# A change to a kernel

A Trainium2 kernel in Tile for eight cores. Each change is traced through the code before it is run; then its result is given, and at the end why.

## The inputs

From the reference program:

~~~python
D_MODEL = 1024
BATCH = 1
SEQ = 512
DEPTH = 1
DA_HEADS = 8
DA_DK = 64
DA_DV = 2 * DA_DK
Q_BLOCK = 128
ML_HEADS = 4
ML_DK = 128
ML_DV = 256
ML_CHUNK = 128
CONV_K = 4
PEER_HEADS = 8
PEER_TOPK = 16
N_KEYS = 128
N_EXPERTS = N_KEYS * N_KEYS
PEER_DKEY = 128
PEER_CHUNK = 128
DA_QK_W = DA_HEADS * 2 * DA_DK
DA_V_W = DA_HEADS * DA_DV
ML_QK_W = ML_HEADS * ML_DK
ML_V_W = ML_HEADS * ML_DV
IN_SIZES = (DA_QK_W, DA_QK_W, DA_V_W, ML_QK_W, ML_QK_W, ML_V_W, ML_V_W,
            ML_HEADS, ML_HEADS, D_MODEL, D_MODEL)
IN_W = sum(IN_SIZES)
ALPHA = (2 * DEPTH) ** 0.25
BETA = (8 * DEPTH) ** -0.25
LN_EPS = 1e-5
kernel_name = "hybrid_diffattn_mlstm_peer_deepnorm_adaln"
~~~

The reference program's inputs, by name, type and shape, before any split over the cores:

~~~text
x: bfloat16 [1, 512, 1024]
c: bfloat16 [1, 1024]
w_ada: bfloat16 [1, 1024, 6144]
b_ada: bfloat16 [1, 6144]
w_in: bfloat16 [1, 1024, 8200]
b_if: bfloat16 [1, 2, 4]
conv_w: bfloat16 [1, 4, 1024]
conv_b: bfloat16 [1, 1024]
da_lambda: bfloat16 [1, 4, 64]
da_subln_g: bfloat16 [1, 128]
ml_norm_g: bfloat16 [1, 1024]
w_br_attn: bfloat16 [1, 1024, 1024]
w_br_mlstm: bfloat16 [1, 1024, 1024]
w_out: bfloat16 [1, 1024, 1024]
ln1_g: bfloat16 [1, 1024]
ln1_b: bfloat16 [1, 1024]
peer_wq: bfloat16 [1, 1024, 1024]
peer_keys: bfloat16 [1, 2, 128, 64]
peer_u: bfloat16 [1, 16384, 1024]
peer_v: bfloat16 [1, 16384, 1024]
ln2_g: bfloat16 [1, 1024]
ln2_b: bfloat16 [1, 1024]
~~~

## The kernel

This version passes the check below. Parts that the changes do not touch are left out, as marked.

~~~python
import math
import numpy as np
import ml_dtypes
import concourse.bass as bass
from concourse import mybir
F32 = mybir.dt.float32
BF = mybir.dt.bfloat16
U32 = mybir.dt.uint32
A = mybir.ActivationFunctionType
O = mybir.AluOpType
X = mybir.AxisListType.X
DBG = None
T = 512
D = 1024
G8 = [list(range(8))]
AX = ("core_a", "core_b", "hbm")
ALPHA = 2.0 ** 0.25
EPS = 1e-5
NEG = -1.0e30
OFF = dict(daq=0, dak=1024, dav=2048, mlq=3072, mlk=3584, mlv=4096, mlo=5120,
           mli=6144, mlf=6148, ga=6152, gm=7176)
def input_shard_spec():
    return {
        "peer_u": (None, AX, None),
        "peer_v": (None, AX, None),
    }
def _consts():
    i = np.arange(128)
    eye = np.eye(128, dtype=np.float32)
# ... lines 30 to 39 left out
CAND = [(0, 16), (1, 8), (2, 5), (3, 4), (4, 3), (5, 2), (6, 2), (7, 2)] + [(j, 1) for j in range(8, 16)]
def kernel(tc, ins, outs):
    nc = tc.nc
    V, S, P, PE = nc.vector, nc.scalar, nc.gpsimd, nc.tensor
    out = outs[0]
    def dump(name, ap):
        if DBG is None:
            return
        t = nc.dram_tensor("dbg_" + name, list(ap.shape), ap.dtype)
        nc.sync.dma_start(t[tuple(slice(None) for _ in ap.shape)], ap)
        DBG["dbg_" + name] = 1
# ... lines 51 to 54 left out
    pid = nc.sync.partition_id()
    head = pid // 2
    other = pid + 1 - (pid % 2) * 2
    mm_i = [0]
    SYNC = mybir.DependencyInfo(mybir.DependencyClass.Sync, mybir.DependencyReason.DATA)
    bulk = []
    def load(dst, src, lag=4):
        d = nc.sync.dma_start(out=dst, in_=src)
        if len(bulk) >= lag:
            tc.add_manual_dep(d.ins, bulk[-lag].ins.name, SYNC, reason="bound the queue")
        bulk.append(d)
    def evac(dst, src):
        mm_i[0] += 1
        if mm_i[0] % 2:
            S.copy(dst, src)
        else:
            V.tensor_copy(dst, src)
    def gather(dst, src, pat="R p f -> S p R f"):
        with tc.collective(replica_groups=G8, shared_outs=[dst], sems=1) as cc:
            (recv,) = cc.sems
            inc = cc.remote_dma_broadcast_einops(dst, src, remote_sem=recv, repeat=pat)
            cc.wait_inc(recv, inc, acquire=[dst])
    def a2a(dst, src, pat="R P S F -> S P R F"):
        with tc.collective(replica_groups=G8, shared_outs=[dst], sems=1) as cc:
            (recv,) = cc.sems
            inc = cc.remote_dma_broadcast_einops(dst, src, remote_sem=recv, rearrange=pat)
            cc.wait_inc(recv, inc, acquire=[dst])
    with (
        tc.sbuf_pool(name="keep", bufs=1) as kp,
        tc.sbuf_pool(name="w16p", bufs=4) as w16p,
        tc.psum_pool(name="psm", bufs=4) as psm,
        tc.psum_pool(name="pst", bufs=2) as pst,
        tc.psum_pool(name="pss", bufs=2) as pss,
        tc.tile_pool(name="drm", bufs=1, space=bass.MemoryType.DRAM) as drm,
    ):
        def mm_t(bf=False):
            return psm.tile([128, 1024], BF, name="mm") if bf else psm.tile([128, 512], F32, name="mm")
        def tr_t():
            return pst.tile([128, 1024], BF, name="tr")
        def sm_t():
            return pss.tile([128, 512], F32, name="sm")
        cb = kp.tile([128, 384], BF, name="cb")
        cf = kp.tile([128, 384], F32, name="cf")
        cint = kp.tile([128, 178], U32, name="cint")
        cvec = kp.tile([128, 8], BF, name="cvec")
        onesb = kp.tile([1, 512], BF, name="onesb")
        negb = kp.tile([1, 128], BF, name="negb")
        onesf = kp.tile([128, 128], F32, name="onesf")
        mhalf = kp.tile([128, 8], F32, name="mhalf")
# ... lines 104 to 108 left out
        V.memset(mhalf[:], -0.5)
        ident, maskN, maskT = (cb[:, i * 128:(i + 1) * 128] for i in range(3))
        identf, triu, pairf = (cf[:, i * 128:(i + 1) * 128] for i in range(3))
        iota7 = cint[:, 0:128]
        code50 = cint[:, 128:178]
        def rsqrt(dst, src):
            P.tensor_tensor(dst, src, mhalf[0:src.shape[0], 0:src.shape[1]], op=O.pow)
        with tc.sbuf_pool(name="ph1", bufs=1) as p1, tc.sbuf_pool(name="ph1b", bufs=2) as p1b:
            wada_src = ins["w_ada"][0].rearrange("(p k) n -> p k n", p=128)
            wada1 = p1.tile([128, 8, 256], BF, name="wada1")
            nc.sync.dma_start(out=wada1[:], in_=wada_src[:, :, bass.ds(pid * 256, 256)])
            bada = p1.tile([6, 128], BF, name="bada")
            nc.sync.dma_start(out=bada[0:2, :], in_=ins["b_ada"][0, bass.ds(pid * 256, 256)].rearrange("(j p) -> j p", p=128))
            nc.sync.dma_start(out=bada[2:6, :], in_=ins["b_ada"][0, bass.ds(pid * 512 + 2048, 512)].rearrange("(j p) -> j p", p=128))
            xs = p1.tile([128, 4, D], BF, name="xs")
            for tb in range(4):
                nc.sync.dma_start(out=xs[:, tb], in_=ins["x"][0, tb * 128:(tb + 1) * 128, :])
            nc.scalar.dma_start(out=cf[:], in_=cf_d[:, :])
            win = ins["w_in"][0].rearrange("(k p) n -> p k n", p=128)
            wn = p1.tile([128, 8, 386], BF, name="wn")
            load(wn[:, :, 0:128], win[:, :, bass.ds(pid * 128 + OFF["mlv"], 128)])
            load(wn[:, :, 128:256], win[:, :, bass.ds(other * 128 + OFF["mlv"], 128)])
            load(wn[:, :, 256:384], win[:, :, bass.ds(pid * 128 + OFF["dav"], 128)])
            with nc.allow_non_contiguous_dma(reason="gate columns"):
                load(wn[:, :, 384:385], win[:, :, bass.ds(head + OFF["mli"], 1)])
                load(wn[:, :, 385:386], win[:, :, bass.ds(head + OFF["mlf"], 1)])
            wt = {}
            def load_w(nm, idx):
                wt[nm] = p1.tile([128, 8, 128], BF, name="w_" + nm)
                load(wt[nm][:], win[:, :, bass.ds(idx * 128 + OFF[nm], 128)])
            load_w("daq", pid)
            load_w("dak", pid)
            cwr = p1.tile([4, 256], BF, name="cwr")
            load(cwr[:, 0:128], ins["conv_w"][0, :, bass.ds(head * 128, 128)])
            load(cwr[:, 128:256], ins["conv_w"][0, :, bass.ds(head * 128 + 512, 128)])
            cbr = p1.tile([1, 256], BF, name="cbr")
            load(cbr[:, 0:128], ins["conv_b"][:, bass.ds(head * 128, 128)])
            load(cbr[:, 128:256], ins["conv_b"][:, bass.ds(head * 128 + 512, 128)])
            bif = p1.tile([128, 2], BF, name="bif")
            load(bif[:, 0:1], ins["b_if"][0, 0:1, bass.ds(head, 1)].partition_broadcast(128))
            load(bif[:, 1:2], ins["b_if"][0, 1:2, bass.ds(head, 1)].partition_broadcast(128))
            lamt = p1.tile([128, 256], BF, name="lamt")
            load(lamt[:], ins["da_lambda"][0].rearrange("a b -> (a b)").partition_broadcast(128))
            grow = p1.tile([2, 128], BF, name="grow")
# ... lines 153 to 159 left out
            cf32 = p1.tile([128, 8], F32, name="cf32")
            th = p1.tile([128, 8], F32, name="cth")
# ... lines 162 to 165 left out
            shl = p1.tile([128, 8, 2], BF, name="shl")
            V.tensor_copy(shl[:, :, 0], th[:])
            V.tensor_sub(shl[:, :, 1], th[:], shl[:, :, 0])
            def ada(w, nj, j0, nm):
                modp = sm_t()
                for j in range(nj):
                    for k in range(8):
                        PE.matmul(modp[:, 2 * j:2 * j + 2], lhsT=w[:, k, j * 128:(j + 1) * 128], rhs=shl[:, k, :],
                                  start=(k == 0), stop=(k == 7))
                PE.matmul(modp[:, 16:16 + nj], lhsT=bada[:], rhs=ident[0:6, j0:j0 + nj], start=True, stop=True)
                modc = p1.tile([128, nj], F32, name=nm + "c")
                mv = modp[:, 0:2 * nj].rearrange("p (j h) -> p j h", h=2)
                V.reduce_sum(modc[:], mv, axis=X)
                V.tensor_add(modc[:], modc[:], modp[:, 16:16 + nj])
                modall = kp.tile([128, 8, nj], F32, name=nm)
                gather(modall[:], modc[:])
                return modall[:].rearrange("p r j -> p (r j)")
            mod1 = ada(wada1, 2, 0, "mod1")
            sc1p = kp.tile([128, 8], F32, name="sc1p")
            V.tensor_scalar_add(sc1p[:], mod1[:, 8:16], 1.0)
            xh = xs
            for tb in range(4):
                st = p1b.tile([128, 2, 6], F32, name="st")
                for hh in range(2):
                    V.bn_stats(st[:, hh, :], xs[:, tb, hh * 512:(hh + 1) * 512])
                ag = p1b.tile([128, 2], F32, name="ag")
                V.bn_aggr(ag[:], st[:].rearrange("p a b -> p (a b)"))
                rs = p1b.tile([128, 1], F32, name="rs")
# ... lines 194 to 196 left out
            hT = p1.tile([128, 8, T], BF, name="hT")
# ... lines 198 to 205 left out
            for k in range(8):
# ... lines 207 to 209 left out
                else:
                    V.tensor_scalar(hT[:, k, :], src, sc1p[:, k:k + 1], mod1[:, k:k + 1], op0=O.mult, op1=O.add)
            wada2 = p1.tile([128, 8, 512], BF, name="xs")
            for hh in range(2):
                load(wada2[:, hh * 4:(hh + 1) * 4], wada_src[:, hh * 4:(hh + 1) * 4, bass.ds(pid * 512 + 2048, 512)])
            cw_ps = sm_t()
            PE.matmul(cw_ps[:, 0:4], lhsT=cwr[:, 0:128], rhs=ident[0:4, 0:4], start=True, stop=True)
            PE.matmul(cw_ps[:, 4:8], lhsT=cwr[:, 128:256], rhs=ident[0:4, 0:4], start=True, stop=True)
            PE.matmul(cw_ps[:, 8:10], lhsT=grow[:], rhs=ident[0:2, 0:2], start=True, stop=True)
            cwc = p1.tile([128, 10], F32, name="cwc")
            V.tensor_copy(cwc[:], cw_ps[:, 0:10])
            gml = p1.tile([128, 2], F32, name="gml")
            V.tensor_scalar_mul(gml[:, 0:1], cwc[:, 8:9], 0.5)
            V.tensor_scalar_mul(gml[:, 1:2], cwc[:, 9:10], 0.8)
            dg = p1.tile([128, 8, 128], BF, name="dg")
            for j in range(8):
                V.tensor_scalar_mul(dg[:, j, :], ident, cwc[:, j:j + 1])
            biff = p1.tile([128, 2], F32, name="biff")
            V.tensor_copy(biff[:], bif[:])
            lp = p1.tile([128, 2], F32, name="lp")
            ljunk = p1.tile([128, 2, 64], F32, name="ljunk")
# ... lines 231 to 233 left out
            nlam = p1.tile([128, 1], F32, name="nlam")
            lpe = p1.tile([128, 2], F32, name="lpe")
            S.activation(lpe[:], lp[:], A.Exp)
            V.scalar_tensor_tensor(nlam[:], lpe[:, 1:2], -0.2, lpe[:, 0:1], op0=O.add, op1=O.subtract)
            def zT(nm):
                ps = mm_t()
                for k in range(8):
                    PE.matmul(ps[:], lhsT=wt[nm][:, k, :], rhs=hT[:, k, :], start=(k == 0), stop=(k == 7))
                return ps
            vml = p1.tile([128, 4, 257], BF, name="vml")
            vda = p1.tile([128, 4, 128], BF, name="vda")
            gif = p1.tile([128, 2, 4], F32, name="gif")
            V.memset(vml[:, :, 256:257], 1.0)
            for tb in range(4):
                ps = mm_t()
                for k in range(8):
                    PE.matmul(ps[:, 0:386], lhsT=hT[:, k, tb * 128:(tb + 1) * 128], rhs=wn[:, k, :], start=(k == 0), stop=(k == 7))
                V.tensor_add(gif[:, :, tb], ps[:, 384:386], biff[:])
                S.copy(vml[:, tb, 0:256], ps[:, 0:256])
                V.tensor_copy(vda[:, tb, :], ps[:, 256:384])
            gi, gf = gif[:, 0, :], gif[:, 1, :]
            ab = p1.tile([128, 4], F32, name="ab")
# ... lines 256 to 258 left out
            lf = p1.tile([128, 4], F32, name="lf")
            V.scalar_tensor_tensor(lf[:], gf, 0.0, ab[:], op0=O.min, op1=O.subtract)
            ex = p1.tile([128, 4], F32, name="ex")
# ... lines 262 to 266 left out
            cc_ = p1.tile([128, 4], F32, name="cc_")
            V.tensor_sub(cc_[:], gi, cum[:, 0:4])
            crow = sm_t()
            for tb in range(4):
                PE.matmul(crow[0:1, tb * 128:(tb + 1) * 128], lhsT=cc_[:, tb:tb + 1], rhs=identf, start=True, stop=True)
            crs = p1.tile([1, 512], F32, name="crs")
            S.copy(crs[:], crow[0:1, :])
            Mr = p1.tile([1, 512], F32, name="Mr")
            V.tensor_tensor_scan(Mr[:], crs[:], crs[:], 0.0, op0=O.max, op1=O.max)
            Mhl = p1.tile([1, 2, 512], BF, name="Mhl")
            V.tensor_copy(Mhl[:, 0, :], Mr[:])
            V.tensor_sub(Mhl[:, 1, :], Mr[:], Mhl[:, 0, :])
            bsb = p1.tile([128, 4], F32, name="bsb")
            V.tensor_sub(bsb[:], gi, cc_[:])
            qT = p1.tile([128, 512], BF, name="qT")
            kT = p1.tile([128, 512], BF, name="kT")
# ... lines 283 to 286 left out
            yaT = p1.tile([128, 8, 64], BF, name="yaT")
            ymT = p1.tile([128, 8, 64], BF, name="ymT")
            ssq = p1.tile([128, 8], F32, name="ssq")
            s0s = p1.tile([128, 4], F32, name="s0s")
            oda = sm_t()
            for qb in range(4):
                n = 128 * (qb + 1)
                pr, sm1 = [], None
                for m in range(2):
# ... lines 296 to 298 left out
                    mx = p1b.tile([128, 1], F32, name=f"mx{m}")
                    V.tensor_reduce(mx[:], sc[:, 0:n], axis=X, op=O.max, negate=True)
                    p = p1b.tile([128, 512], F32, name=f"p{m}")
                    if m == 0:
                        acc = s0s[:, qb:qb + 1]
                    else:
                        sm1 = p1b.tile([128, 1], F32, name="sm1")
# ... lines 306 to 310 left out
                a = p1b.tile([128, 512], BF, name="a")
# ... lines 312 to 315 left out
                aT = p1b.tile([128, 512], BF, name="aT")
# ... lines 317 to 319 left out
                junk = p1b.tile([128, 256], BF, name="junk")
                S.activation(junk[:, 0:128], oda[:, qb * 128:(qb + 1) * 128], A.Square, accum_out=ssq[:, qb:qb + 1])
            qkT = {}
            for nm, ci in [("mlq", 0), ("mlk", 1)]:
                ps = zT(nm)
                pre = p1.tile([128, 515], BF, name="pre_" + nm)
                V.memset(pre[:, 0:3], 0.0)
# ... lines 327 to 331 left out
                tq = p1b.tile([128, 512], F32, name="E")
                S.activation(tq[:], cv[:], A.Tanh, scale=0.5)
                qkT[nm] = p1.tile([128, 512], BF, name="T_" + nm)
# ... lines 335 to 344 left out
            emt = p1.tile([128, 4], F32, name="emt")
            V.tensor_add(emt[:], bsb[:], cum[:, 8:12])
            S.activation(emt[:], emt[:], A.Exp, scale=-1.0)
            PT = p1.tile([128, 4, 512], BF, name="PT")
            for j in range(4):
                E = p1b.tile([128, 512], F32, name="E")
# ... lines 351 to 357 left out
            sa = p1.tile([128, 4], F32, name="sa")
# ... lines 359 to 363 left out
            for qb in range(4):
                yb = p1b.tile([128, 128], BF, name="yb")
                V.tensor_scalar_mul(yb[:], oda[:, qb * 128:(qb + 1) * 128], sa[:, qb:qb + 1])
                PE.transpose(tp[:, qb * 128:(qb + 1) * 128], yb[:], ident)
            V.tensor_scalar_mul(yaT[:].rearrange("p s t -> p (s t)"), tp[:, 0:512], gml[:, 1:2])
            yaall = kp.tile([128, 8, 64], BF, name="yaall")
            a2a(yaall[:], yaT[:])
            ps = zT("mlo")
            to = p1.tile([128, 512], BF, name="to")
            S.activation(to[:], ps[:], A.Tanh, scale=0.5)
            sgo = p1.tile([128, 512], BF, name="sgo")
            V.tensor_scalar(sgo[:], to[:], 1.0, gml[:, 0:1], op0=O.add, op1=O.mult)
            gates = p1.tile([128, 8, 2, 64], BF, name="gates")
            for i, nm in enumerate(["ga", "gm"]):
                ps = zT(nm)
                S.activation(gates[:, :, i, :], ps[:].rearrange("p (s t) -> p s t", s=8), A.Tanh, scale=0.5)
            nums = []
            nq = p1.tile([128, 4], F32, name="nq")
            for tb in range(4):
                nu = mm_t()
                for j in range(tb + 1):
                    PE.matmul(nu[:, 0:257], lhsT=PT[:, j, tb * 128:(tb + 1) * 128], rhs=vml[:, j, :], start=(j == 0), stop=(j == tb))
                nums.append(nu)
                junk = p1b.tile([128, 256], BF, name="junk")
# ... lines 388 to 396 left out
            for tb in range(4):
                yb = p1b.tile([128, 128], BF, name="yb")
                V.tensor_scalar_mul(yb[:], nums[tb][:, 0:128], nq[:, tb:tb + 1])
                PE.transpose(tp[:, tb * 128:(tb + 1) * 128], yb[:], ident)
            V.tensor_mul(ymT[:].rearrange("p s t -> p (s t)"), tp[:, 0:512], sgo[:])
            ymall = kp.tile([128, 8, 64], BF, name="ymall")
            a2a(ymall[:], ymT[:])
            gall = kp.tile([128, 8, 2, 64], BF, name="gall")
            a2a(gall[:].rearrange("p r a t -> p r (a t)"), gates[:].rearrange("p s a t -> p s (a t)"))
            mod2 = ada(wada2, 4, 2, "mod2")
            mrow_ps = sm_t()
            PE.matmul(mrow_ps[0:32, 0:128], lhsT=mod2, rhs=identf, start=True, stop=True)
            mrow = p1.tile([32, 128], F32, name="mrow")
            S.copy(mrow[:], mrow_ps[0:32, 0:128])
            mrow_d = drm.tile([32, 128], F32, name="mrow_d")
            nc.sync.dma_start(out=mrow_d[:], in_=mrow[:])
            rows = kp.tile([128, 4, 512], F32, name="rows")
            mrow_f = mrow_d[:].rearrange("(q d) c -> q (d c)", q=4)
            for dh in range(2):
                for q in range(4):
                    nc.sync.dma_start(out=rows[dh * 64:(dh + 1) * 64, q, :],
                                      in_=mrow_f[q, dh * 512:(dh + 1) * 512].partition_broadcast(64))
            wD = {}
            names = ["w_br_attn", "w_br_mlstm", "w_out", "peer_wq"]
            uT = kp.tile([128, 16, 8, 128], BF, name="uT")
            for q4 in range(4):
                for e in range(q4 * 4, q4 * 4 + 4):
                    un = p1.tile([128, D], BF, name="un", bufs=3)
                    load(un[:], ins["peer_u"][0, e * 128:(e + 1) * 128, :])
                    tp = tr_t()
                    for k in range(8):
                        PE.transpose(tp[:, k * 128:(k + 1) * 128], un[:, k * 128:(k + 1) * 128], ident)
                    evac(uT[:, e].rearrange("p k e -> p (k e)"), tp[:])
                nm = names[q4]
                wD[nm] = w16p.tile([128, 8, D], BF, name="w16")
                src = ins[nm][0].rearrange("(k p) n -> p k n", p=128)
                for hh in range(8):
                    load(wD[nm][:, hh:hh + 1], src[:, hh:hh + 1])
        with tc.sbuf_pool(name="ph2", bufs=1, reuse_waits="tile") as p2, tc.sbuf_pool(name="ph2b", bufs=4, reuse_waits="tile") as p2b:
            xres = p2.tile([128, 512], BF, name="xres")
            lnr = p2.tile([128, 4, 512], BF, name="lnr")
            for dh in range(2):
                load(xres[dh * 64:(dh + 1) * 64, :], ins["x"][0, bass.ds(pid * 64, 64), dh * 512:(dh + 1) * 512])
                for i, nm in enumerate(["ln1_g", "ln1_b", "ln2_g", "ln2_b"]):
                    load(lnr[dh * 64:(dh + 1) * 64, i, :], ins[nm][0, dh * 512:(dh + 1) * 512].partition_broadcast(64))
            kn = p2.tile([128, 2, 64], BF, name="kn")
            load(kn[:], ins["peer_keys"][0].rearrange("a n d -> n a d"))
            def proj(w, act):
                ps = mm_t()
                for j in range(8):
                    for r in range(8):
                        PE.matmul(ps[:, j * 64:(j + 1) * 64], lhsT=w[:, r, j * 128:(j + 1) * 128], rhs=act[:, r, :], start=(r == 0), stop=(r == 7))
                return ps
            sc2b = p2.tile([128, 512], F32, name="sc2b")
            gt1h = p2.tile([128, 512], F32, name="gt1h")
# ... lines 452 to 454 left out
            ya_ = p2.tile([128, 8, 64], F32, name="ya_")
            V.scalar_tensor_tensor(ya_[:], gall[:, :, 0, :], 1.0, pa[:].rearrange("p (j t) -> p j t", j=8), op0=O.add, op1=O.mult)
            pm = proj(wD["w_br_mlstm"], ymall)
            ym_ = p2.tile([128, 8, 64], F32, name="ym_")
            V.scalar_tensor_tensor(ym_[:], gall[:, :, 1, :], 1.0, pm[:].rearrange("p (j t) -> p j t", j=8), op0=O.add, op1=O.mult)
            yT = p2.tile([128, 8, 64], BF, name="yT")
            V.tensor_add(yT[:], ya_[:], ym_[:])
            po = mm_t()
            for dh in range(2):
                for k in range(8):
                    PE.matmul(po[dh * 64:(dh + 1) * 64, :], lhsT=yT[:, k, :], rhs=wD["w_out"][:, k, dh * 512:(dh + 1) * 512], start=(k == 0), stop=(k == 7))
            def lnorm(dst, src, nm, g, b):
                st = p2.tile([128, 6], F32, name=nm + "st")
                V.bn_stats(st[:], src)
                ag = p2.tile([128, 2], F32, name=nm + "ag")
                V.bn_aggr(ag[:], st[:])
                V.scalar_tensor_tensor(ag[:, 1:2], ag[:, 0:1], ag[:, 0:1], ag[:, 1:2], op0=O.mult, op1=O.add)
                pp = sm_t()
                PE.matmul(pp[:, 0:2], lhsT=pairf, rhs=ag[:], start=True, stop=True)
                mu = p2.tile([128, 2], F32, name=nm + "mu")
                V.tensor_copy(mu[:], pp[:, 0:2])
                var = p2.tile([128, 1], F32, name=nm + "var")
                V.scalar_tensor_tensor(var[:], mu[:, 0:1], mu[:, 0:1], mu[:, 1:2], op0=O.mult, op1=O.subtract)
                V.tensor_scalar(var[:], var[:], -1.0, EPS, op0=O.mult, op1=O.add)
                rsqrt(var[:], var[:])
                V.scalar_tensor_tensor(src, src, mu[:, 0:1], g, op0=O.subtract, op1=O.mult)
                V.scalar_tensor_tensor(dst, src, var[:], b, op0=O.mult, op1=O.add)
            u1 = p2.tile([128, 512], F32, name="u1")
            V.tensor_mul(u1[:], po[:], gt1h[:])
            V.scalar_tensor_tensor(u1[:], xres[:], ALPHA, u1[:], op0=O.mult, op1=O.add)
            x1 = p2.tile([128, 512], F32, name="x1")
            lnorm(x1[:], u1[:], "l1", lnr[:, 0, :], lnr[:, 1, :])
            h2f = p2.tile([128, 512], F32, name="h2f")
            S.copy(h2f[:], x1[:])
            h2 = p2.tile([128, 512], BF, name="h2")
            lnorm(h2[:], h2f[:], "l2", sc2b[:], rows[:, 1, :])
            tp = tr_t()
            for j in range(4):
                PE.transpose(tp[:, j * 128:(j + 1) * 128], h2[:, j * 128:(j + 1) * 128], ident)
            h2T = p2.tile([128, 4, 2, 64], BF, name="h2T")
            V.tensor_copy(h2T[:].rearrange("p j d t -> p (j d t)"), tp[:, 0:512])
            h2all = p2.tile([128, 8, 512], BF, name="h2all")
            gather(h2all[:], h2T[:].rearrange("p j d t -> p (j d t)"))
            h2v = h2all[:].rearrange("p r (j d t) -> p r j d t", j=4, d=2)
            dump("x1", x1[:])
            dump("h2", h2[:])
            keysT = p2.tile([128, 128], BF, name="keysT")
            tp = tr_t()
            PE.transpose(tp[:, 0:128], kn[:].rearrange("n a d -> n (a d)"), ident)
            V.tensor_copy(keysT[:], tp[:, 0:128])
            irep = p2.tile([128, 128, 16], BF, name="irep")
            P.iota(irep[:], pattern=[[1, 128], [0, 16]], base=0, channel_multiplier=0, allow_small_or_imprecise_dtypes=True)
            j16 = p2b.tile([128, 16, 128], BF, name="t4k")
# ... lines 508 to 513 left out
            qpT = p2.tile([128, 8, 64], BF, name="qpT")
            S.copy(qpT[:].rearrange("p h t -> p (h t)"), pq[:])
            ss = p2.tile([128, 2, 4, 128], U32, name="ss")
            sv = p2.tile([128, 2, 4, 16], F32, name="sv")
# ... lines 518 to 530 left out
            siu = p2.tile([128, 2, 4, 16], U32, name="siu")
            V.tensor_scalar(siu[:], sv[:].bitcast(U32), 127, None, op0=O.bitwise_and)
            sirep = p2b.tile([128, 16, 8, 16], BF, name="t4k")
            S.copy(sirep[:], siu[:].rearrange("p a g j -> p j (a g)").unsqueeze(3).to_broadcast([128, 16, 8, 16]))
            cand = p2.tile([128, 4, 50], F32, name="cand")
# ... lines 536 to 544 left out
            cv = p2.tile([128, 4, 16], F32, name="cv")
# ... lines 546 to 550 left out
            ef = p2.tile([128, 4, 16], F32, name="ef")
            V.tensor_tensor(ef[:], cv[:], cv[:, :, 0:1].to_broadcast([128, 4, 16]), op=O.subtract)
            S.activation(ef[:], ef[:], A.Exp)
            jj = p2.tile([128, 2, 4, 16], U32, name="jj")
            V.tensor_scalar(jj[:, 0], cv[:].bitcast(U32), 255, 4, op0=O.bitwise_and, op1=O.logical_shift_right)
            V.tensor_scalar(jj[:, 1], cv[:].bitcast(U32), 15, None, op0=O.bitwise_and)
            jf = p2.tile([128, 128], BF, name="jf")
            V.tensor_copy(jf[:], jj[:].rearrange("p i g k -> p (i g k)"))
            eq = p2b.tile([128, 16, 128], BF, name="t4k")
# ... lines 560 to 563 left out
            vals = p2.tile([128, 192], BF, name="vals")
            V.tensor_tensor(vals[:, 0:128], eq[:, 0], eq[:, 1], op=O.add)
            es = p2.tile([128, 4], F32, name="es")
            V.reduce_sum(es[:], ef[:], axis=X)
            V.reciprocal(es[:], es[:])
            V.tensor_tensor(vals[:, 128:192].rearrange("p (g k) -> p g k", g=4), ef[:], es[:].unsqueeze(2).to_broadcast([128, 4, 16]), op=O.mult)
            dump("vals", vals[:])
            vsel = p2.tile([128, 3, 64], BF, name="vsel")
            for hh in range(2):
                vps = sm_t()
                for q in range(3):
                    PE.matmul(vps[hh * 64:(hh + 1) * 64, q * 64:(q + 1) * 64],
                              lhsT=vals[hh * 64:(hh + 1) * 64, q * 64:(q + 1) * 64],
                              rhs=ident[hh * 64:(hh + 1) * 64, hh * 64:(hh + 1) * 64], start=True, stop=True)
                V.tensor_copy(vsel[hh * 64:(hh + 1) * 64].rearrange("p q t -> p (q t)"), vps[hh * 64:(hh + 1) * 64, 0:192])
            gsend = [w16p.tile([128, 8, 16, 64], BF, name="w16")[:].rearrange("p s e t -> p (s e t)").rearrange("p (h s e t) -> p h s e t", h=2, s=8, e=16)][0]
            grecv = [w16p.tile([128, 8, 16, 64], BF, name="w16")[:].rearrange("p s e t -> p (s e t)").rearrange("p (h s e t) -> p h s e t", h=2, s=8, e=16)][0]
            for q in range(4):
                oa = p2b.tile([128, 128, 16], BF, name="t4k")
                ob = p2b.tile([128, 128, 16], BF, name="t4k")
                tsl = slice(q * 16, (q + 1) * 16)
                V.tensor_tensor(ob[:], irep[:], vsel[:, 1, tsl].unsqueeze(1).to_broadcast([128, 128, 16]), op=O.is_equal)
                V.tensor_tensor(ob[:], ob[:], vsel[:, 2, tsl].unsqueeze(1).to_broadcast([128, 128, 16]), op=O.mult)
                V.tensor_tensor(oa[:], irep[:], vsel[:, 0, tsl].unsqueeze(1).to_broadcast([128, 128, 16]), op=O.is_equal)
                for t4 in range(4):
# ... lines 589 to 593 left out
                    dst = gsend[:, h].rearrange("p s e t -> p (s e) t")[:, :, tq0:tq0 + 4]
                    S.copy(dst, gp[:].rearrange("p (t i) -> p i t", t=4))
                if q % 2 == 1:
                    h = q // 2
                    a2a(grecv[:, h].rearrange("p r e t -> p r (e t)"), gsend[:, h].rearrange("p s e t -> p s (e t)"))
            actT = w16p.tile([128, 16, 512], BF, name="w16")
            for e in range(16):
                ps = mm_t()
                for kk in range(8):
                    dh, j = kk // 4, kk % 4
                    PE.matmul(ps[:], lhsT=uT[:, e, kk, :], rhs=h2v[:, :, j, dh, :], start=(kk == 0), stop=(kk == 7))
                S.activation(actT[:, e, :], ps[:], A.Gelu)
            vt = p2.tile([128, 16, D], BF, name="vt")
            vsrc = ins["peer_v"][0].rearrange("(e p) d -> p e d", p=128)
            for q in range(16):
                load(vt[:, q:q + 1], vsrc[:, q:q + 1])
            wTt = w16p.tile([128, 16, 512], BF, name="w16")
            for h in range(2):
# ... lines 612 to 616 left out
            NP = 4
            yfb = w16p.tile([128, 2, NP, 8, 2, 64], BF, name="w16")
            yfT = [yfb[:, 0, i] for i in range(NP)]
            yfr = [yfb[:, 1, i] for i in range(NP)]
            for c in range(8):
                ps = mm_t()
                cc8 = (c % 2) * 4 + c // 2
                for e in range(16):
                    PE.matmul(ps[:], lhsT=vt[:, e, cc8 * 128:(cc8 + 1) * 128], rhs=wTt[:, e, :], start=(e == 0), stop=(e == 15))
                evac(yfT[c // 2][:, :, c % 2, :], ps[:].rearrange("p (s t) -> p s t", s=8))
                if c % 2 == 1:
# ... lines 628 to 634 left out
            o1 = p2.tile([128, 512], F32, name="ya_")
            V.tensor_mul(o1[:], yp[:], rows[:, 3, :])
            V.scalar_tensor_tensor(o1[:], x1[:], ALPHA, o1[:], op0=O.mult, op1=O.add)
            ob_ = p2.tile([128, 512], BF, name="ob_")
            lnorm(ob_[:], o1[:], "l3", lnr[:, 2, :], lnr[:, 3, :])
            oall = p2.tile([128, 8, 512], BF, name="h2all")
            gather(oall[:], ob_[:], "R p f -> S p R f")
            for dh in range(2):
                nc.sync.dma_start(out=out[0].rearrange("(r t) d -> t r d", r=8)[:, :, dh * 512:(dh + 1) * 512], in_=oall[dh * 64:(dh + 1) * 64])
~~~

## The check

Each version is built for the chip and then run in the instruction-level simulator with its race detector on. The run must end, and the outputs must be finite and agree with the reference within bounds. A version can fail by a data race, a semaphore race, a deadlock, NaN or inf, wrong values, a read of memory that it has not written, or a refusal by the build. The simulator fills memory that was never written with NaN and refuses most reads of bytes that still belong to an earlier tile. Tile gives a tile its slot at its first write; tiles of one tag take their slots in the order in which the code first writes them, while other ready work may be reordered; a deadlock over slots is found when the kernel is built.

## Change 1, to the kernel above

~~~diff
--- before.py
+++ after.py
@@ -69,16 +69,21 @@
             S.copy(dst, src)
         else:
             V.tensor_copy(dst, src)
+    cur = {}
+    def open_cc(dsts):
+        cur["ctx"] = tc.collective(replica_groups=G8, shared_outs=dsts, sems=len(dsts))
+        cur["cc"] = cur["ctx"].__enter__()
+        cur["sems"] = list(cur["cc"].sems)
+    def close_cc():
+        cur["ctx"].__exit__(None, None, None)
     def gather(dst, src, pat="R p f -> S p R f"):
-        with tc.collective(replica_groups=G8, shared_outs=[dst], sems=1) as cc:
-            (recv,) = cc.sems
-            inc = cc.remote_dma_broadcast_einops(dst, src, remote_sem=recv, repeat=pat)
-            cc.wait_inc(recv, inc, acquire=[dst])
+        cc, recv = cur["cc"], cur["sems"].pop(0)
+        inc = cc.remote_dma_broadcast_einops(dst, src, remote_sem=recv, repeat=pat)
+        cc.wait_inc(recv, inc, acquire=[dst])
     def a2a(dst, src, pat="R P S F -> S P R F"):
-        with tc.collective(replica_groups=G8, shared_outs=[dst], sems=1) as cc:
-            (recv,) = cc.sems
-            inc = cc.remote_dma_broadcast_einops(dst, src, remote_sem=recv, rearrange=pat)
-            cc.wait_inc(recv, inc, acquire=[dst])
+        cc, recv = cur["cc"], cur["sems"].pop(0)
+        inc = cc.remote_dma_broadcast_einops(dst, src, remote_sem=recv, rearrange=pat)
+        cc.wait_inc(recv, inc, acquire=[dst])
     with (
         tc.sbuf_pool(name="keep", bufs=1) as kp,
         tc.sbuf_pool(name="w16p", bufs=4) as w16p,
@@ -111,6 +116,10 @@
         identf, triu, pairf = (cf[:, i * 128:(i + 1) * 128] for i in range(3))
         iota7 = cint[:, 0:128]
         code50 = cint[:, 128:178]
+        xres = kp.tile([128, 512], BF, name="xres")
+        lnr = kp.tile([128, 4, 512], BF, name="lnr")
+        kn = kp.tile([128, 2, 64], BF, name="kn")
+        uT = kp.tile([128, 16, 8, 128], BF, name="uT")
         def rsqrt(dst, src):
             P.tensor_tensor(dst, src, mhalf[0:src.shape[0], 0:src.shape[1]], op=O.pow)
         with tc.sbuf_pool(name="ph1", bufs=1) as p1, tc.sbuf_pool(name="ph1b", bufs=2) as p1b:
@@ -125,13 +134,15 @@
                 nc.sync.dma_start(out=xs[:, tb], in_=ins["x"][0, tb * 128:(tb + 1) * 128, :])
             nc.scalar.dma_start(out=cf[:], in_=cf_d[:, :])
             win = ins["w_in"][0].rearrange("(k p) n -> p k n", p=128)
-            wn = p1.tile([128, 8, 386], BF, name="wn")
+            wn_ = p1.tile([128, 3, D], BF, name="wn")
+            wnb = p1.tile([128, 8, 2], BF, name="wnb")
+            wn = wn_[:].rearrange("p a d -> p (a d)").rearrange("p (k c) -> p k c", k=8)
             load(wn[:, :, 0:128], win[:, :, bass.ds(pid * 128 + OFF["mlv"], 128)])
             load(wn[:, :, 128:256], win[:, :, bass.ds(other * 128 + OFF["mlv"], 128)])
             load(wn[:, :, 256:384], win[:, :, bass.ds(pid * 128 + OFF["dav"], 128)])
             with nc.allow_non_contiguous_dma(reason="gate columns"):
-                load(wn[:, :, 384:385], win[:, :, bass.ds(head + OFF["mli"], 1)])
-                load(wn[:, :, 385:386], win[:, :, bass.ds(head + OFF["mlf"], 1)])
+                load(wnb[:, :, 0:1], win[:, :, bass.ds(head + OFF["mli"], 1)])
+                load(wnb[:, :, 1:2], win[:, :, bass.ds(head + OFF["mlf"], 1)])
             wt = {}
             def load_w(nm, idx):
                 wt[nm] = p1.tile([128, 8, 128], BF, name="w_" + nm)
@@ -166,6 +177,12 @@
             shl = p1.tile([128, 8, 2], BF, name="shl")
             V.tensor_copy(shl[:, :, 0], th[:])
             V.tensor_sub(shl[:, :, 1], th[:], shl[:, :, 0])
+            mods = {nm: kp.tile([128, 8, nj], F32, name=nm) for nm, nj in [("mod1", 2), ("mod2", 4)]}
+            yaall = kp.tile([128, 8, 64], BF, name="yaall")
+            ymall = kp.tile([128, 8, 64], BF, name="ymall")
+            gall = kp.tile([128, 8, 2, 64], BF, name="gall")
+            gall_f = gall[:].rearrange("p r a t -> p r (a t)")
+            open_cc([mods["mod1"][:], mods["mod2"][:], yaall[:], gall_f, ymall[:]])
             def ada(w, nj, j0, nm):
                 modp = sm_t()
                 for j in range(nj):
@@ -177,7 +194,7 @@
                 mv = modp[:, 0:2 * nj].rearrange("p (j h) -> p j h", h=2)
                 V.reduce_sum(modc[:], mv, axis=X)
                 V.tensor_add(modc[:], modc[:], modp[:, 16:16 + nj])
-                modall = kp.tile([128, 8, nj], F32, name=nm)
+                modall = mods[nm]
                 gather(modall[:], modc[:])
                 return modall[:].rearrange("p r j -> p (r j)")
             mod1 = ada(wada1, 2, 0, "mod1")
@@ -212,6 +229,18 @@
             wada2 = p1.tile([128, 8, 512], BF, name="xs")
             for hh in range(2):
                 load(wada2[:, hh * 4:(hh + 1) * 4], wada_src[:, hh * 4:(hh + 1) * 4, bass.ds(pid * 512 + 2048, 512)])
+            wD = {}
+            for nm in ["w_br_attn", "w_br_mlstm", "w_out", "peer_wq"]:
+                wD[nm] = w16p.tile([128, 8, D], BF, name="w16")
+                src = ins[nm][0].rearrange("(k p) n -> p k n", p=128)
+                for hh in range(8):
+                    load(wD[nm][:, hh:hh + 1], src[:, hh:hh + 1])
+                if nm == "w_br_mlstm":
+                    for dh in range(2):
+                        load(xres[dh * 64:(dh + 1) * 64, :], ins["x"][0, bass.ds(pid * 64, 64), dh * 512:(dh + 1) * 512])
+                        for i, nm2 in enumerate(["ln1_g", "ln1_b", "ln2_g", "ln2_b"]):
+                            load(lnr[dh * 64:(dh + 1) * 64, i, :], ins[nm2][0, dh * 512:(dh + 1) * 512].partition_broadcast(64))
+                    load(kn[:], ins["peer_keys"][0].rearrange("a n d -> n a d"))
             cw_ps = sm_t()
             PE.matmul(cw_ps[:, 0:4], lhsT=cwr[:, 0:128], rhs=ident[0:4, 0:4], start=True, stop=True)
             PE.matmul(cw_ps[:, 4:8], lhsT=cwr[:, 128:256], rhs=ident[0:4, 0:4], start=True, stop=True)
@@ -247,7 +276,9 @@
             for tb in range(4):
                 ps = mm_t()
                 for k in range(8):
-                    PE.matmul(ps[:, 0:386], lhsT=hT[:, k, tb * 128:(tb + 1) * 128], rhs=wn[:, k, :], start=(k == 0), stop=(k == 7))
+                    PE.matmul(ps[:, 0:384], lhsT=hT[:, k, tb * 128:(tb + 1) * 128], rhs=wn[:, k, :], start=(k == 0), stop=(k == 7))
+                for k in range(8):
+                    PE.matmul(ps[:, 384:386], lhsT=hT[:, k, tb * 128:(tb + 1) * 128], rhs=wnb[:, k, :], start=(k == 0), stop=(k == 7))
                 V.tensor_add(gif[:, :, tb], ps[:, 384:386], biff[:])
                 S.copy(vml[:, tb, 0:256], ps[:, 0:256])
                 V.tensor_copy(vda[:, tb, :], ps[:, 256:384])
@@ -269,7 +300,8 @@
             crow = sm_t()
             for tb in range(4):
                 PE.matmul(crow[0:1, tb * 128:(tb + 1) * 128], lhsT=cc_[:, tb:tb + 1], rhs=identf, start=True, stop=True)
-            crs = p1.tile([1, 512], F32, name="crs")
+            crs_ = p1b.tile([128, 512], F32, name="p1")
+            crs = crs_[0:1]
             S.copy(crs[:], crow[0:1, :])
             Mr = p1.tile([1, 512], F32, name="Mr")
             V.tensor_tensor_scan(Mr[:], crs[:], crs[:], 0.0, op0=O.max, op1=O.max)
@@ -319,6 +351,19 @@
                     PE.matmul(oda[:, qb * 128:(qb + 1) * 128], lhsT=aT[:, kb * 128:(kb + 1) * 128], rhs=vda[:, kb, :], start=(kb == 0), stop=(kb == qb))
                 junk = p1b.tile([128, 256], BF, name="junk")
                 S.activation(junk[:, 0:128], oda[:, qb * 128:(qb + 1) * 128], A.Square, accum_out=ssq[:, qb:qb + 1])
+            mod2 = ada(wada2, 4, 2, "mod2")
+            mrow_ps = sm_t()
+            PE.matmul(mrow_ps[0:32, 0:128], lhsT=mod2, rhs=identf, start=True, stop=True)
+            mrow = p1.tile([32, 128], F32, name="mrow")
+            S.copy(mrow[:], mrow_ps[0:32, 0:128])
+            mrow_d = drm.tile([32, 128], F32, name="mrow_d")
+            nc.sync.dma_start(out=mrow_d[:], in_=mrow[:])
+            rows = kp.tile([128, 4, 512], F32, name="rows")
+            mrow_f = mrow_d[:].rearrange("(q d) c -> q (d c)", q=4)
+            for dh in range(2):
+                for q in range(4):
+                    nc.sync.dma_start(out=rows[dh * 64:(dh + 1) * 64, q, :],
+                                      in_=mrow_f[q, dh * 512:(dh + 1) * 512].partition_broadcast(64))
             qkT = {}
             for nm, ci in [("mlq", 0), ("mlk", 1)]:
                 ps = zT(nm)
@@ -366,7 +411,6 @@
                 V.tensor_scalar_mul(yb[:], oda[:, qb * 128:(qb + 1) * 128], sa[:, qb:qb + 1])
                 PE.transpose(tp[:, qb * 128:(qb + 1) * 128], yb[:], ident)
             V.tensor_scalar_mul(yaT[:].rearrange("p s t -> p (s t)"), tp[:, 0:512], gml[:, 1:2])
-            yaall = kp.tile([128, 8, 64], BF, name="yaall")
             a2a(yaall[:], yaT[:])
             ps = zT("mlo")
             to = p1.tile([128, 512], BF, name="to")
@@ -377,6 +421,7 @@
             for i, nm in enumerate(["ga", "gm"]):
                 ps = zT(nm)
                 S.activation(gates[:, :, i, :], ps[:].rearrange("p (s t) -> p s t", s=8), A.Tanh, scale=0.5)
+            a2a(gall_f, gates[:].rearrange("p s a t -> p s (a t)"))
             nums = []
             nq = p1.tile([128, 4], F32, name="nq")
             for tb in range(4):
@@ -399,48 +444,9 @@
                 V.tensor_scalar_mul(yb[:], nums[tb][:, 0:128], nq[:, tb:tb + 1])
                 PE.transpose(tp[:, tb * 128:(tb + 1) * 128], yb[:], ident)
             V.tensor_mul(ymT[:].rearrange("p s t -> p (s t)"), tp[:, 0:512], sgo[:])
-            ymall = kp.tile([128, 8, 64], BF, name="ymall")
             a2a(ymall[:], ymT[:])
-            gall = kp.tile([128, 8, 2, 64], BF, name="gall")
-            a2a(gall[:].rearrange("p r a t -> p r (a t)"), gates[:].rearrange("p s a t -> p s (a t)"))
-            mod2 = ada(wada2, 4, 2, "mod2")
-            mrow_ps = sm_t()
-            PE.matmul(mrow_ps[0:32, 0:128], lhsT=mod2, rhs=identf, start=True, stop=True)
-            mrow = p1.tile([32, 128], F32, name="mrow")
-            S.copy(mrow[:], mrow_ps[0:32, 0:128])
-            mrow_d = drm.tile([32, 128], F32, name="mrow_d")
-            nc.sync.dma_start(out=mrow_d[:], in_=mrow[:])
-            rows = kp.tile([128, 4, 512], F32, name="rows")
-            mrow_f = mrow_d[:].rearrange("(q d) c -> q (d c)", q=4)
-            for dh in range(2):
-                for q in range(4):
-                    nc.sync.dma_start(out=rows[dh * 64:(dh + 1) * 64, q, :],
-                                      in_=mrow_f[q, dh * 512:(dh + 1) * 512].partition_broadcast(64))
-            wD = {}
-            names = ["w_br_attn", "w_br_mlstm", "w_out", "peer_wq"]
-            uT = kp.tile([128, 16, 8, 128], BF, name="uT")
-            for q4 in range(4):
-                for e in range(q4 * 4, q4 * 4 + 4):
-                    un = p1.tile([128, D], BF, name="un", bufs=3)
-                    load(un[:], ins["peer_u"][0, e * 128:(e + 1) * 128, :])
-                    tp = tr_t()
-                    for k in range(8):
-                        PE.transpose(tp[:, k * 128:(k + 1) * 128], un[:, k * 128:(k + 1) * 128], ident)
-                    evac(uT[:, e].rearrange("p k e -> p (k e)"), tp[:])
-                nm = names[q4]
-                wD[nm] = w16p.tile([128, 8, D], BF, name="w16")
-                src = ins[nm][0].rearrange("(k p) n -> p k n", p=128)
-                for hh in range(8):
-                    load(wD[nm][:, hh:hh + 1], src[:, hh:hh + 1])
-        with tc.sbuf_pool(name="ph2", bufs=1, reuse_waits="tile") as p2, tc.sbuf_pool(name="ph2b", bufs=4, reuse_waits="tile") as p2b:
-            xres = p2.tile([128, 512], BF, name="xres")
-            lnr = p2.tile([128, 4, 512], BF, name="lnr")
-            for dh in range(2):
-                load(xres[dh * 64:(dh + 1) * 64, :], ins["x"][0, bass.ds(pid * 64, 64), dh * 512:(dh + 1) * 512])
-                for i, nm in enumerate(["ln1_g", "ln1_b", "ln2_g", "ln2_b"]):
-                    load(lnr[dh * 64:(dh + 1) * 64, i, :], ins[nm][0, dh * 512:(dh + 1) * 512].partition_broadcast(64))
-            kn = p2.tile([128, 2, 64], BF, name="kn")
-            load(kn[:], ins["peer_keys"][0].rearrange("a n d -> n a d"))
+            close_cc()
+        with tc.sbuf_pool(name="ph2b", bufs=4, reuse_waits="tile") as p2b, tc.sbuf_pool(name="ph2", bufs=1, reuse_waits="tile") as p2:
             def proj(w, act):
                 ps = mm_t()
                 for j in range(8):
@@ -463,6 +469,7 @@
             for dh in range(2):
                 for k in range(8):
                     PE.matmul(po[dh * 64:(dh + 1) * 64, :], lhsT=yT[:, k, :], rhs=wD["w_out"][:, k, dh * 512:(dh + 1) * 512], start=(k == 0), stop=(k == 7))
+            scr = p2.tile([128, 512], F32, name="scr")
             def lnorm(dst, src, nm, g, b):
                 st = p2.tile([128, 6], F32, name=nm + "st")
                 V.bn_stats(st[:], src)
@@ -477,27 +484,37 @@
                 V.scalar_tensor_tensor(var[:], mu[:, 0:1], mu[:, 0:1], mu[:, 1:2], op0=O.mult, op1=O.subtract)
                 V.tensor_scalar(var[:], var[:], -1.0, EPS, op0=O.mult, op1=O.add)
                 rsqrt(var[:], var[:])
-                V.scalar_tensor_tensor(src, src, mu[:, 0:1], g, op0=O.subtract, op1=O.mult)
-                V.scalar_tensor_tensor(dst, src, var[:], b, op0=O.mult, op1=O.add)
+                V.scalar_tensor_tensor(scr[:], src, mu[:, 0:1], g, op0=O.subtract, op1=O.mult)
+                V.scalar_tensor_tensor(dst, scr[:], var[:], b, op0=O.mult, op1=O.add)
             u1 = p2.tile([128, 512], F32, name="u1")
             V.tensor_mul(u1[:], po[:], gt1h[:])
             V.scalar_tensor_tensor(u1[:], xres[:], ALPHA, u1[:], op0=O.mult, op1=O.add)
             x1 = p2.tile([128, 512], F32, name="x1")
             lnorm(x1[:], u1[:], "l1", lnr[:, 0, :], lnr[:, 1, :])
-            h2f = p2.tile([128, 512], F32, name="h2f")
-            S.copy(h2f[:], x1[:])
             h2 = p2.tile([128, 512], BF, name="h2")
-            lnorm(h2[:], h2f[:], "l2", sc2b[:], rows[:, 1, :])
+            lnorm(h2[:], x1[:], "l2", sc2b[:], rows[:, 1, :])
             tp = tr_t()
             for j in range(4):
                 PE.transpose(tp[:, j * 128:(j + 1) * 128], h2[:, j * 128:(j + 1) * 128], ident)
             h2T = p2.tile([128, 4, 2, 64], BF, name="h2T")
             V.tensor_copy(h2T[:].rearrange("p j d t -> p (j d t)"), tp[:, 0:512])
             h2all = p2.tile([128, 8, 512], BF, name="h2all")
+            gsend = [w16p.tile([128, 8, 16, 64], BF, name="w16")[:].rearrange("p s e t -> p (s e t)").rearrange("p (h s e t) -> p h s e t", h=2, s=8, e=16)][0]
+            grecv = [w16p.tile([128, 8, 16, 64], BF, name="w16")[:].rearrange("p s e t -> p (s e t)").rearrange("p (h s e t) -> p h s e t", h=2, s=8, e=16)][0]
+            open_cc([h2all[:]] + [grecv[:, h].rearrange("p r e t -> p r (e t)") for h in range(2)])
             gather(h2all[:], h2T[:].rearrange("p j d t -> p (j d t)"))
             h2v = h2all[:].rearrange("p r (j d t) -> p r j d t", j=4, d=2)
             dump("x1", x1[:])
             dump("h2", h2[:])
+            for e2 in range(8):
+                un = p2b.tile([128, 2, D], BF, name="t4k")
+                for e in range(2):
+                    load(un[:, e], ins["peer_u"][0, (e2 * 2 + e) * 128:(e2 * 2 + e + 1) * 128, :])
+                for e in range(2):
+                    tp = tr_t()
+                    for k in range(8):
+                        PE.transpose(tp[:, k * 128:(k + 1) * 128], un[:, e, k * 128:(k + 1) * 128], ident)
+                    evac(uT[:, e2 * 2 + e].rearrange("p k e -> p (k e)"), tp[:])
             keysT = p2.tile([128, 128], BF, name="keysT")
             tp = tr_t()
             PE.transpose(tp[:, 0:128], kn[:].rearrange("n a d -> n (a d)"), ident)
@@ -569,16 +586,16 @@
             V.tensor_tensor(vals[:, 128:192].rearrange("p (g k) -> p g k", g=4), ef[:], es[:].unsqueeze(2).to_broadcast([128, 4, 16]), op=O.mult)
             dump("vals", vals[:])
             vsel = p2.tile([128, 3, 64], BF, name="vsel")
-            for hh in range(2):
-                vps = sm_t()
-                for q in range(3):
-                    PE.matmul(vps[hh * 64:(hh + 1) * 64, q * 64:(q + 1) * 64],
-                              lhsT=vals[hh * 64:(hh + 1) * 64, q * 64:(q + 1) * 64],
-                              rhs=ident[hh * 64:(hh + 1) * 64, hh * 64:(hh + 1) * 64], start=True, stop=True)
-                V.tensor_copy(vsel[hh * 64:(hh + 1) * 64].rearrange("p q t -> p (q t)"), vps[hh * 64:(hh + 1) * 64, 0:192])
-            gsend = [w16p.tile([128, 8, 16, 64], BF, name="w16")[:].rearrange("p s e t -> p (s e t)").rearrange("p (h s e t) -> p h s e t", h=2, s=8, e=16)][0]
-            grecv = [w16p.tile([128, 8, 16, 64], BF, name="w16")[:].rearrange("p s e t -> p (s e t)").rearrange("p (h s e t) -> p h s e t", h=2, s=8, e=16)][0]
-            for q in range(4):
+            def sel():
+                for hh in range(2):
+                    vps = sm_t()
+                    for q in range(3):
+                        PE.matmul(vps[hh * 64:(hh + 1) * 64, q * 64:(q + 1) * 64],
+                                  lhsT=vals[hh * 64:(hh + 1) * 64, q * 64:(q + 1) * 64],
+                                  rhs=ident[hh * 64:(hh + 1) * 64, hh * 64:(hh + 1) * 64], start=True, stop=True)
+                    V.tensor_copy(vsel[hh * 64:(hh + 1) * 64].rearrange("p q t -> p (q t)"), vps[hh * 64:(hh + 1) * 64, 0:192])
+            actT = w16p.tile([128, 16, 512], BF, name="w16")
+            def g_chunk(q):
                 oa = p2b.tile([128, 128, 16], BF, name="t4k")
                 ob = p2b.tile([128, 128, 16], BF, name="t4k")
                 tsl = slice(q * 16, (q + 1) * 16)
@@ -596,13 +613,22 @@
                 if q % 2 == 1:
                     h = q // 2
                     a2a(grecv[:, h].rearrange("p r e t -> p r (e t)"), gsend[:, h].rearrange("p s e t -> p s (e t)"))
-            actT = w16p.tile([128, 16, 512], BF, name="w16")
-            for e in range(16):
+            def act_block(e):
                 ps = mm_t()
                 for kk in range(8):
                     dh, j = kk // 4, kk % 4
                     PE.matmul(ps[:], lhsT=uT[:, e, kk, :], rhs=h2v[:, :, j, dh, :], start=(kk == 0), stop=(kk == 7))
                 S.activation(actT[:, e, :], ps[:], A.Gelu)
+            with tc.manual_schedule(engines={mybir.EngineType.PE}):
+                for e in range(9):
+                    act_block(e)
+                sel()
+                for q in range(4):
+                    act_block(9 + q)
+                    g_chunk(q)
+                for e in range(13, 16):
+                    act_block(e)
+            close_cc()
             vt = p2.tile([128, 16, D], BF, name="vt")
             vsrc = ins["peer_v"][0].rearrange("(e p) d -> p e d", p=128)
             for q in range(16):
@@ -618,6 +644,8 @@
             yfb = w16p.tile([128, 2, NP, 8, 2, 64], BF, name="w16")
             yfT = [yfb[:, 0, i] for i in range(NP)]
             yfr = [yfb[:, 1, i] for i in range(NP)]
+            oall = p2.tile([128, 8, 512], BF, name="h2all")
+            open_cc([yfr[i].rearrange("p r a t -> p r (a t)") for i in range(NP)] + [oall[:]])
             for c in range(8):
                 ps = mm_t()
                 cc8 = (c % 2) * 4 + c // 2
@@ -637,7 +665,7 @@
             V.scalar_tensor_tensor(o1[:], x1[:], ALPHA, o1[:], op0=O.mult, op1=O.add)
             ob_ = p2.tile([128, 512], BF, name="ob_")
             lnorm(ob_[:], o1[:], "l3", lnr[:, 2, :], lnr[:, 3, :])
-            oall = p2.tile([128, 8, 512], BF, name="h2all")
             gather(oall[:], ob_[:], "R p f -> S p R f")
+            close_cc()
             for dh in range(2):
                 nc.sync.dma_start(out=out[0].rearrange("(r t) d -> t r d", r=8)[:, :, dh * 512:(dh + 1) * 512], in_=oall[dh * 64:(dh + 1) * 64])
~~~

### Trace

1. The diff, hunk by hunk.
- Helpers: `gather` and `a2a` stop opening their own `tc.collective`. They pop one semaphore from a list that `open_cc` fills, and `close_cc` exits the context.
- Pool `keep`: `xres`, `lnr`, `kn` and `uT` are declared there. The first three leave `ph2`; `uT` was already in `keep`.
- `wn` becomes a 3072-element tile viewed as `[128, 8, 384]`, plus `wnb` `[128, 8, 2]` for the gate columns.
- First collective: `mods`, `yaall`, `ymall` and `gall` are made early and opened with five semaphores.
- The `wD` loads, and those of `xres`, `lnr` and `kn`, move to just after `wada2`.
- The gate matmul splits in two; `crs` borrows tag `p1` of `ph1b`.
- The `mod2` block and `rows` move after the attention loop; the gates' `a2a` moves before the numerators.
- Pools `ph2b` and `ph2` swap; `lnorm` writes a scratch `scr` and `h2f` goes.
- `gsend` and `grecv` are named earlier; the second collective has three semaphores; the `uT` transposes move into `ph2` through tag `t4k`.
- The expert blocks interleave with `sel` and `g_chunk` under `manual_schedule` on PE.
- The third collective has four `yfr` views and `oall`.

2. Semaphore counts. Does any pop run dry or meet the wrong destination? First list: `[mod1, mod2, yaall, gall_f, ymall]`. Calls in code order: `ada(wada1…)`, `ada(wada2…)`, `a2a(yaall…)`, `a2a(gall_f…)`, `a2a(ymall…)`. That is five pops in list order. Second list: `h2all`, then `grecv` halves 0 and 1. The calls are `gather(h2all…)`, then `g_chunk(1)` and `g_chunk(3)` through `if q % 2 == 1`, so three. Third list: four `yfr` and `oall`. Lines 628 to 634 are left out; the loop `if c % 2 == 1` runs for c = 1, 3, 5, 7, which fits four exchanges, and `gather(oall…)` is the fifth. Within one collective each semaphore carries one exchange and one `wait_inc(recv, inc, acquire=[dst])`, so no two of its exchanges share a count. The Trainium skill warns that two DMAs in flight on one semaphore can satisfy a wait early; a separate `recv` per exchange of a collective avoids that.

3. Opening early. Could a peer write a destination while it holds other data? `mods`, `yaall`, `ymall` and `gall` are `keep` tiles with tags of their own, used by nothing before. `grecv` is a `w16` tile, so its slot comes from a freed `wD`. `oall` shares tag `h2all`, whose last readers are the `act_block` matmuls; those precede the third `open_cc` in code, and `shared_outs` names the view, so tile dependencies cover the reuse. How the builder arranges the readiness signal is not printed and is not guessed at.

4. Slots of `w16`, four of 16384 bytes. `wD` takes all four: attn, mlstm, w_out, peer_wq. The first three are last read by `proj` and the `po` matmuls, before `h2`. Later first writes are `grecv` (at the opening or at its exchange), `actT` in `act_block(0)`, and `gsend` in `g_chunk(0)`. That is three tiles for three freed slots, whichever comes first. `wTt` takes the slot of `peer_wq`, read by the projection into `pq`. `yfb` needs one more: `gsend` is finished after `g_chunk(3)`'s exchange, and `grecv` and `actT` after `wTt`. None of these waits on `yfb`. No cycle forms.

5. The `t4k` tag, four slots of 4096 bytes. `un` `[128, 2, 1024]` in BF is 4096 bytes, equal to the others. Eight `un` tiles come before `j16`. Trip e2 = 0 fills slot 0, trip 3 slot 3, trip 4 waits for trip 0's transposes, trip 7 for trip 3's. Their evacuations use `tr_t` and `evac`, which need nothing later. `load` adds a dependency on the fourth earlier load only, so the chain runs backward in code. `uT` blocks 0 to 15 are all written as `e2 * 2 + e`, before `act_block` reads them.

6. PSUM tag `sm`, two slots, at the moved `ada`. `oda` is live until the `yb` scaling, so it holds one slot. `modp` and then `mrow_ps` want the other. Could `cum` hold it? Its definition is left out (lines 262 to 266); `cum[:, 8:12]` is read by `emt` after the moved block. If `cum` were an `sm` tile, `modp` would wait for the `emt` addition. That addition reads `bsb` and `cum`, neither derived from `mod2`, and other ready work may be reordered ahead of `modp`. So even that case does not by itself close a cycle; what is printed shows no dependence of `emt` on `mod2` or `rows`.

7. The split gate matmul. Group one fills `ps[:, 0:384]` over k = 0..7, then group two starts at `ps[:, 384:386]` in the same bank. The Trainium skill, on PSUM, says a starting matmul clears written-bits across the bank but leaves the data. Group one is complete after its k = 7, so its sums survive; group two overwrites at k = 0 and adds at k = 1..7. 386 × 4 = 1544 bytes fits the bank. All of `wn` columns 0:384 and both columns of `wnb` are loaded before this, so nothing unwritten is read.

8. `crs`. `crs_ = p1b.tile([128, 512], F32, name="p1")` has the same shape as `p{m}` for m = 1. Only row 0 is written, and only `crs[:]`, which is row 0, is read by the scan. It precedes the attention loop in tag order, so the two `p1` slots turn over normally.

9. `lnorm`. Formerly `src` was overwritten, hence the `h2f` copy. Now the first operation writes `scr[:]` and the second reads it, so `x1` stays intact for `o1` (`x1[:], ALPHA`). The three calls reuse one `scr`; each is a write followed by a read on VectorE, ordered by tile tracking. `g` is `sc2b` or an `lnr` row as before; all operands start at partition 0.

10. `mod2` early. `wada2` loads follow `xs`'s last readers by tag; `shl`, `bada` and `ident` are earlier writes. `rows` is written by DMA from `mrow_d` and read in `ph2`. `modall = mods[nm]` for "mod1" and "mod2" matches nj 2 and 4.

11. PE order in the manual block. Blocks 0..8 need `h2all` and `uT`, then `sel()` needs `vals`, then pairs 9+q and q, then 13..15; 9 + 4 + 3 = 16 blocks. Does any early block wait on a later PE instruction? `ps` is evacuated by `A.Gelu` on ScalarE into `actT`, which has a slot (step 4). Four `mm` slots turn over through ScalarE. `sel` writes `vsel` on VectorE before `oa` and `ob` read it. `vals` depends on PE work ahead of the block. The exchange in `g_chunk(1)` is sent by all eight cores in the same order, so cores do not cross-wait. Lines 589 to 593 are left out; `dst` still writes `gsend[:, h]`.

12. Space. `ph2` side: `xres` 1024, `lnr` 4096 and `kn` 256 move from `ph2` to `keep`, and `h2f` 2048 gives way to `scr` 2048, so the sum is unchanged. `ph1` side: +5376 from those three, −6144 for three `un`, −2048 for `crs`, and `wn` 6176 becomes 6144 + 32. The sum falls.

13. Weighing. No certain fault appears in any hunk. The riskiest new access is the remote write into `grecv`, opened while the `w16` slots still turn over; it is closed by the naming in `open_cc([h2all[:]] + [grecv[:, h]…])` together with the freed `wD` slots counted in step 4. The residual doubt is over long-open collectives holding ordinary work inside them and slot pressure in tag `sm`. The forecast is that the version passes.

Verdict before the run: it passes the check (chance of passing: 71 in 100).

### Result

The version passed the check.

## Why change 1 passed

A near version deadlocked:

~~~text
concourse.bass_interp.DeadlockException: Deadlock detected!
Tile xs_366 (needed by I-367, InstDMACopy from kernel.py::62) is waiting for a slot of tag 'xs' (without tag= or offset=, a tile's tag is its name) of pool 'ph1' (bufs=1); all of that tag's slots are held by xs_357.
If the tiles on a line above must be live at the same time, raise bufs= for their tag or give some of them another tag.
Core 0, ins I-372, InstDMACopy from kernel.py::62 deadlocked waiting for instruction I-367, InstDMACopy from kernel.py::62 to complete in instruction I-372
[cut]
~~~

From that version to this one:

~~~diff
--- before.py
+++ after.py
@@ -242,18 +242,4 @@
                             load(lnr[dh * 64:(dh + 1) * 64, i, :], ins[nm2][0, dh * 512:(dh + 1) * 512].partition_broadcast(64))
                     load(kn[:], ins["peer_keys"][0].rearrange("a n d -> n a d"))
-            uns = []
-            for q in range(5):
-                n = (4, 3, 4, 3, 2)[q]
-                un = p1.tile([128, 4, D], BF, name="xs") if q % 2 == 0 else p1.tile([128, 3, D], BF, name="wn")
-                e0 = (0, 4, 7, 11, 14)[q]
-                for e in range(n):
-                    load(un[:, e], ins["peer_u"][0, (e0 + e) * 128:(e0 + e + 1) * 128, :])
-                    uns.append(un[:, e])
-            def u_transposes():
-                for e in range(16):
-                    tp = tr_t()
-                    for k in range(8):
-                        PE.transpose(tp[:, k * 128:(k + 1) * 128], uns[e][:, k * 128:(k + 1) * 128], ident)
-                    evac(uT[:, e].rearrange("p k e -> p (k e)"), tp[:])
             cw_ps = sm_t()
             PE.matmul(cw_ps[:, 0:4], lhsT=cwr[:, 0:128], rhs=ident[0:4, 0:4], start=True, stop=True)
@@ -461,5 +447,5 @@
             a2a(ymall[:], ymT[:])
             close_cc()
-        with tc.sbuf_pool(name="ph2", bufs=1, reuse_waits="tile") as p2, tc.sbuf_pool(name="ph2b", bufs=4, reuse_waits="tile") as p2b:
+        with tc.sbuf_pool(name="ph2b", bufs=4, reuse_waits="tile") as p2b, tc.sbuf_pool(name="ph2", bufs=1, reuse_waits="tile") as p2:
             def proj(w, act):
                 ps = mm_t()
@@ -521,4 +507,13 @@
             dump("x1", x1[:])
             dump("h2", h2[:])
+            for e2 in range(8):
+                un = p2b.tile([128, 2, D], BF, name="t4k")
+                for e in range(2):
+                    load(un[:, e], ins["peer_u"][0, (e2 * 2 + e) * 128:(e2 * 2 + e + 1) * 128, :])
+                for e in range(2):
+                    tp = tr_t()
+                    for k in range(8):
+                        PE.transpose(tp[:, k * 128:(k + 1) * 128], un[:, e, k * 128:(k + 1) * 128], ident)
+                    evac(uT[:, e2 * 2 + e].rearrange("p k e -> p (k e)"), tp[:])
             keysT = p2.tile([128, 128], BF, name="keysT")
             tp = tr_t()
@@ -600,5 +595,4 @@
                                   rhs=ident[hh * 64:(hh + 1) * 64, hh * 64:(hh + 1) * 64], start=True, stop=True)
                     V.tensor_copy(vsel[hh * 64:(hh + 1) * 64].rearrange("p q t -> p (q t)"), vps[hh * 64:(hh + 1) * 64, 0:192])
-            u_transposes()
             actT = w16p.tile([128, 16, 512], BF, name="w16")
             def g_chunk(q):
~~~

The easiest place to break was the buffering of `peer_u`.

In the near version five `un` tiles reused `ph1` tags `xs` and `wn`, both with bufs=1, and their loads were issued before `cw_ps`. All sixteen blocks stayed in `uns` until `u_transposes()`, called in the second phase after the definition of `sel` and before `actT`. The first `xs` block could follow `wada2`, but the third tile (q = 2) needs `xs` again while the first is still unread: its transposes read `ph1` tiles after that pool has closed, and their `tr` tiles come behind the one of the `h2` transposes. The message names exactly that: `xs_366` waits for the one slot, held by `xs_357`, and `I-372`, another load, waits on `I-367`. The numbering shows that `xs_357` is the first `un` tile and not `wada2`: the eight numbers up to `xs_366` are its four loads, the `wn` tile and that tile's three loads, while `wada2` is followed by its own two loads and the thirty-two of `wD`.

This version transposes each `un` in the same trip that loads it: `un = p2b.tile([128, 2, D], BF, name="t4k")` with four slots, then `PE.transpose` and `evac` into `uT`. Trip 4 needs only trip 0's transposes, which precede it. The `load` chain points only backward. The rule, that a tile's slot frees only after its last access, here its last reader, fits the code and the message.

On a chip. No chip run of this version is shown, and a pass in the simulator leaves that open.

The trace in hindsight. The forecast was right. Step 5 decided it: four `t4k` slots, eight `un` tiles, each consumed in its own trip, trip 4 waiting on trip 0.

Step 12's count holds: `xres`, `lnr` and `kn` only changed pool, `scr` replaces `h2f` at 2048 bytes each, `mods` and the other outputs of the first collective were already in `keep`, and the `ph1` side changes by 5376 − 6144 − 2048 = −2816 bytes.

Steps 2, 6 and 11 leaned on left-out lines. The pass settles the doubt over `sm` slots at the build and the doubt over long-open collectives in the simulator.

To carry over. When loads are hoisted into tiles of a shared tag, count the tiles first written before the first one's last reader appears in the code, and compare that with bufs; where the count is larger, check whether that reader depends on the waiting write or on work behind it, since other ready work may be reordered.
